# A change to a kernel

A Trainium2 kernel in Tile. Each change is traced through the code before it is run; then its result is given, and at the end why.

## The inputs

From the reference program:

~~~python
D_MODEL = 2048
BATCH = 1
SEQ = 128
DEPTH = 2
DEC_BATCH = 1
DEC_SEQ = 128
PAST_LEN = 128
GRID_W = 64
A_WIDTH = 1024
A_HEADS = 8
A_DK = A_WIDTH // A_HEADS
A_DV = A_WIDTH // A_HEADS
B_WIDTH = 1024
B_GROUPS = 4
B_CHUNK = 128
C_GROUPS = 4
SCAN_CHUNK = 64
D_FF = 5632
CONV_W = 3
N_HGRN_LAYERS = (DEPTH + 1) // 2
IN_WIDTH_0 = 5 * A_WIDTH + 2 * B_WIDTH
IN_SPLITS = (A_WIDTH, 2 * A_WIDTH, 3 * A_WIDTH, 4 * A_WIDTH, 5 * A_WIDTH, 5 * A_WIDTH + B_WIDTH)
EPS = 1e-6
kernel_name = 'hybrid_hgrn2_gmlp_fnet_convffn_diffusion_step'
_first_inputs = setup_inputs
_narrow_inputs = setup_inputs
~~~

The reference program's inputs, by name, type and shape:

~~~text
x_prompt: float32 [1, 128, 2048]
x_sample: float32 [1, 128, 2048]
state_l0_hgrn: float32 [1, 2, 8, 128, 128]
c: float32 [1, 2048]
c_ctx: float32 [2048]
mod_w_0: float32 [2048, 12288]
mod_b_0: float32 [12288]
norm1_0: float32 [2048]
w_in_0: float32 [2048, 7168]
hgrn_lb: float32 [2, 2, 1024]
hgrn_gnorm_0: float32 [128]
gmlp_vnorm_0: float32 [1024]
gmlp_ws_0: float32 [4, 128, 128]
gmlp_bs_0: float32 [4, 128]
w_out_0: float32 [2048, 2048]
norm2_0: float32 [2048]
ffn_up_0: float32 [2048, 11264]
ffn_conv_w_0: float32 [3, 11264]
ffn_conv_b_0: float32 [11264]
ffn_down_0: float32 [5632, 2048]
mod_w_1: float32 [2048, 12288]
mod_b_1: float32 [12288]
norm1_1: float32 [2048]
w_out_1: float32 [2048, 2048]
norm2_1: float32 [2048]
ffn_up_1: float32 [2048, 11264]
ffn_conv_w_1: float32 [3, 11264]
ffn_conv_b_1: float32 [11264]
ffn_down_1: float32 [5632, 2048]
final_norm: float32 [2048]
~~~

## The kernel

This version passes the check below. Parts that the changes do not touch are left out, as marked.

~~~python
from collections import deque
from contextlib import ExitStack
import numpy as np
import concourse.bass as bass
import concourse.tile as tile
from concourse import mybir
from concourse._compat import with_exitstack
# ... lines 8 to 13 stand in the diff
P = 128
D = 2048
KD = D // P
T = 256
HEADS = 8
FF = 5632
NFT = FF // P
# ... lines 21 to 33 stand in the diff
C_LB = C_MODB + 2 * 96
C_GN = C_LB + 32
C_VN = C_GN + 1
N_CST = C_VN + 8
# ... lines 38 to 52 stand in the diff
        self.units.append([ap, len(steps), None, pool, len(self.order[pool])])
        self.order[pool].append(u)
        for s in steps:
            s["u"] = u
            self.steps.append(s)
    def call(self, fn):
        self.steps.append(dict(kind="call", fn=fn))
    def run(self):
        nc = self.nc
        todo = [s for s in self.steps if s["kind"] == "main"]
        state = dict(split=0, dma=0)
# ... lines 64 to 73 stand in the diff
            self.units[s["u"]][1] -= 1
            loads()
        def split_next():
            s = todo[state["split"]]
            if s["u"] >= state["dma"]:
                return False
            raw = self.units[s["u"]][2]
            wh = self.hl_pool.tile([P, 2, 512], F32R, tag="wh", name="wh")
# ... lines 82 to 95 stand in the diff
            if s["kind"] == "call":
                s["fn"]()
            elif s["kind"] == "ahead":
                while state["split"] < done + s["n"] and split_next():
                    pass
            elif s["kind"] == "raw":
                loaded(s)
                s["fn"](self.units[s["u"]][2])
                used(s)
# ... lines 105 to 120 stand in the diff
                done += 1
# ... lines 122 to 128 stand in the diff
                f = q.popleft()
                if f is None:
                    break
                f()
    def flush(self):
        while self.bg or self.tails:
            self.some()
        self.hurry()
    def hurry(self):
        while self.soon:
            self.soon.popleft()()
    def until(self, flag):
        while flag not in self.flags:
            assert self.bg or self.tails, flag
            self.some()
    def flag(self, name, queue=None):
        (self.bg if queue is None else queue).append(lambda: self.flags.add(name))
@with_exitstack
def backbone_kernel(ctx: ExitStack, tc: tile.TileContext, a: dict):
    nc = tc.nc
    const = ctx.enter_context(tc.tile_pool(name="const", bufs=1))
    raw_pool = ctx.enter_context(tc.tile_pool(name="raw", bufs=RAW_BUFS))
    hl_pool = ctx.enter_context(tc.tile_pool(name="hl", bufs=HL_BUFS))
    tmp = ctx.enter_context(tc.tile_pool(name="tmp", bufs=2))
    acc_pool = ctx.enter_context(tc.tile_pool(name="acc", bufs=ACC_BUFS, space=PSUM))
    misc_pool = ctx.enter_context(tc.tile_pool(name="misc", bufs=MISC_BUFS, space=PSUM))
    mod_pool = ctx.enter_context(tc.tile_pool(name="modacc", bufs=1, space=PSUM))
    phase = ExitStack()
    def mod_bank():
        return mod_pool.tile([P, 512], F32, tag="modacc", name="modacc")
    def misc():
        return misc_pool.tile([P, 512], F32, tag="misc", name="misc")
    def acc():
        return acc_pool.tile([P, 512], F32, tag="acc", name="acc")
    X = const.tile([P, KD, T], F32, name="X")
    H = const.tile([P, KD, 512], F32R, name="H")
    held = {}
    late = {}
    cst = const.tile([P, N_CST], F32, name="cst")
# ... lines 168 to 180 stand in the diff
        return held["G0"][:, i]
    def vec(c, n=1):
        return cst[:, c : c + n]
    def setup():
        early = st.pools["early"]
        cond = early.tile([P, 2, KD], F32, tag="cond", name="cond", bufs=1)
        nc.sync.dma_start(out=cond, in_=a["cond"])
        nc.sync.dma_start(out=cst, in_=a["cst"])
        nc.sync.dma_start(out=ident, in_=a["ident"])
        for i in range(4):
# ... lines 191 to 198 stand in the diff
        nc.vector.tensor_max(out=top, in0=raw_lb[:, :, 0], in1=raw_lb[:, :, 1])
        for j in range(2):
            nc.vector.tensor_sub(out=lbt[:, j], in0=raw_lb[:, :, j], in1=top)
        nc.scalar.activation(out=lbt, in_=lbt, func=AF.Exp)
        nc.vector.tensor_add(out=top, in0=lbt[:, 0], in1=lbt[:, 1])
        nc.vector.reciprocal(out=top, in_=top)
        nc.vector.tensor_mul(out=lb[:, 0], in0=lbt[:, 0], in1=top)
        nc.vector.tensor_scalar(
            out=lb[:, 1], in0=lb[:, 0], scalar1=-1.0, scalar2=1.0, op0=ALU.mult, op1=ALU.add
        )
        for g in range(2):
            nc.scalar.activation(out=cs[:, :, 3 + 4 * g], in_=cond[:, g], func=AF.Silu)
        for i in range(4):
            sq = early.tile([P, 4 * T], F32, tag="xsq", name="xsq", bufs=1)
            x4 = X[:, 4 * i : 4 * i + 4].rearrange("p k t -> p (k t)")
# ... lines 214 to 223 left out
    def setup_mixers(pool):
# ... lines 225 to 228 left out
        nc.gpsimd.tensor_copy(out=t, in_=mx["cmask"])
        t = mx["zeros"] = pool.tile([P, P], F32R, tag="zeros", name="zeros")
        nc.gpsimd.tensor_scalar(out=t, in0=ident, scalar1=0.0, scalar2=None, op0=ALU.mult)
        t = mx["starts"] = pool.tile([P, T], F32, tag="starts", name="starts")
# ... lines 233 to 239 stand in the diff
            for c in range(n):
                cc = slice(c * P, (c + 1) * P)
                nc.tensor.transpose(col[:, cc], ms[:, cc], ident)
            store(col[:, : n * P].rearrange("p (c j r) -> p r c j", j=4, r=32)[:, 0:rows])
        st.soon.append(close)
    def mod_first(kt0, n):
        ps = []
        width = n * P
        per = 2048 // width
        steps = KD // per
        def store(col):
            out = mods[:, 0:2, :, kt0 : kt0 + n]
            for g in range(2):
                nc.vector.tensor_reduce(
                    out=out[:, :, g], in_=col[:, 4 * g : 4 * g + 2], op=ALU.add, axis=mybir.AxisListType.X
                )
            bias = vec(C_MODB, 32).rearrange("p (s k) -> p s k", s=2)[:, :, kt0 : kt0 + n]
            for g in range(2):
                nc.vector.tensor_tensor(out=out[:, :, g], in0=out[:, :, g], in1=bias, op=ALU.add)
        def unit(s, u):
            def fn(raw):
                if s == 0 and u == 0:
                    ps.append(mod_bank())
                for k in range(per):
                    j = k % 4
                    nc.tensor.matmul(
                        ps[0][32 * j : 32 * j + 32, :width],
                        lhsT=cs[:, per * u + k, 3 - s : 35 - s],
                        rhs=raw[:, width * k : width * (k + 1)],
                        start=(s == 0 and u == 0 and k < 4),
                        stop=(s == 1 and u == steps - 1 and k >= per - 4),
                    )
                if s == 1 and u == steps - 1:
                    mod_close(ps[0], n, 8, store)
            return fn
        i0 = kt0 * 2
        for s in range(2):
            for u in range(steps):
                yield a["mod0"][i0 + s * steps + u], [dict(kind="raw", fn=unit(s, u))]
# ... lines 279 to 352 stand in the diff
    mod_todo = deque(mod_units())
    mod_rate = [0.0, 0.0]
# ... lines 355 to 361 stand in the diff
    def share_mods():
        mod_rate[1] += mod_rate[0]
        while mod_rate[1] >= 1.0:
            mod_rate[1] -= 1.0
            put_mod()
    stat = {}
    def add_square(t):
        if t == 0:
            stat["late"] = []
        if t >= 12:
            sq = late["pool"].tile([P, T], F32, tag="sq4", name="sq4", bufs=4)
            nc.scalar.activation(out=sq, in_=X[:, t], func=AF.Square)
            stat["late"].append(sq)
            return
        sq = tmp.tile([P, T], F32, tag="sq", name="sq")
        nc.gpsimd.tensor_tensor(out=sq, in0=X[:, t], in1=X[:, t], op=ALU.mult)
        if t == 0:
            nc.gpsimd.tensor_copy(out=ssum, in_=sq)
        else:
            nc.gpsimd.tensor_tensor(out=ssum, in0=ssum, in1=sq, op=ALU.add)
    def rsqrt_mean(sums, n, width):
        v = tmp.tile([P, width], F32, tag=f"rv{width}", name="rv")
        y = tmp.tile([P, width], F32, tag=f"ry{width}", name="ry")
        r = tmp.tile([P, width], F32, tag=f"rr{width}", name="rr")
        nc.vector.tensor_scalar(
            out=v, in0=sums, scalar1=1.0 / n, scalar2=EPS, op0=ALU.mult, op1=ALU.add
# ... lines 388 to 390 left out
        nc.vector.scalar_tensor_tensor(
            out=r, in0=y, scalar=-0.5, in1=y, op0=ALU.mult, op1=ALU.mult
        )
        nc.vector.tensor_mul(out=r, in0=r, in1=v)
        nc.vector.scalar_tensor_tensor(out=r, in0=r, scalar=1.5, in1=y, op0=ALU.add, op1=ALU.mult)
        return r
    def spread(r):
        out = []
        for g in range(r.shape[1]):
            d = tmp.tile([P, P], F32, tag="rd", name="rd", bufs=4)
            nc.vector.tensor_scalar_mul(d, ones, r[:, g : g + 1])
            out.append(d)
        return out
    def across(ps, spreads):
        for g, d in enumerate(spreads):
            nc.tensor.matmul(ps[:, g * P : (g + 1) * P], lhsT=d, rhs=ident, start=True, stop=True)
    def sum_tokens(x, first, last):
        if first:
            stat["ps"] = misc()
        for g in range(2):
            nc.tensor.matmul(
# ... lines 412 to 414 left out
                start=(first and g == 0),
                stop=(last and g == 1),
                skip_group_check=True,
            )
    def norm_rows():
        d = spread(rsqrt_mean(stat["ps"][:, 0:2], D, 2))
        def rows():
            ps = misc()
            across(ps, d)
            nc.scalar.copy(out=rstd, in_=ps[:, 0:T])
        return rows
    def set_amul(gain, sec, k0=0, n=KD):
        nc.vector.scalar_tensor_tensor(
            out=amul[:, :, k0 : k0 + n],
            in0=mods[:, sec, :, k0 : k0 + n],
            scalar=1.0,
            in1=vec(gain + k0, n).unsqueeze(1).to_broadcast([P, 2, n]),
            op0=ALU.add,
            op1=ALU.mult,
        )
    def put_norm(gain, sec=None, ahead=HL_BUFS):
        rows = []
# ... lines 437 to 442 stand in the diff
                sum_tokens(x, i == 0, i == len(parts) - 1)
            rows.append(norm_rows())
        for _ in range(FILL[0]):
            put_mod()
        st.steps.append(dict(kind="ahead", n=ahead))
        st.call(sums)
# ... lines 449 to 454 stand in the diff
        nc.vector.tensor_tensor(
            out=out[:, n : 2 * n], in0=src, in1=out[:, 0:n].bitcast(F32), op=ALU.subtract
# ... lines 457 to 475 stand in the diff
        def pre(kts):
            while len(made) < min(upto, kts[0] + 6):
                make_h(len(made), shift)
                made.append(0)
        return pre
    HI, LO = slice(0, T), slice(T, 512)
    def t_products(ps, wh, wl, rhs, kts, first, last):
        for j in range(4):
            b, jj = divmod(j, 2)
            c = slice(j * P, (j + 1) * P)
            for i, kt in enumerate(kts):
                for n, (w, xs) in enumerate(((wh, HI), (wh, LO), (wl, HI))):
                    nc.tensor.matmul(
                        ps[b][:, jj * T : (jj + 1) * T],
                        lhsT=w[:, i, c],
                        rhs=rhs(kt)[:, xs],
                        start=(kt == first and n == 0 and jj == 0),
                        stop=(kt == last and n == 2 and jj == 1),
                        skip_group_check=True,
                    )
    def n_products(ps, wh, wl, rhs, kts, first, last):
        for g in range(2):
            hi, lo = slice(g * P, (g + 1) * P), slice(T + g * P, T + (g + 1) * P)
            for i, kt in enumerate(kts):
                for n, (xs, w) in enumerate(((hi, wh), (hi, wl), (lo, wh))):
                    nc.tensor.matmul(
                        ps[g][:, :],
                        lhsT=rhs(kt)[:, xs],
                        rhs=w[:, i, :],
                        start=(kt == first and n == 0),
                        stop=(kt == last and n == 2),
                    )
    def put_unit(ap, kt0, first, last, products, rhs, ps, end, pre=None):
        steps = []
        for half in range(ap.shape[-1] // 1024):
            kts = (kt0 + 2 * half, kt0 + 2 * half + 1)
            def fn(wh, wl, kts=kts):
                if kts[0] == first:
# ... lines 514 to 522 left out
    def put_group(weight, index, nk, products, rhs, end, pre=None, after=None):
        ps = []
# ... lines 525 to 531 left out
    def put_mixers():
# ... lines 533 to 535 left out
            def tile(*args, **kw):
                return held["mixers"].tile(*args, **{"bufs": 1, **kw})
# ... lines 538 to 547 left out
        def store(out, ps, spill, func, queue=st.bg, front=False):
# ... lines 549 to 560 left out
        def end_z(pair):
            def end(ps, spill=None):
# ... lines 563 to 587 left out
        def end_t(name, block, func):
            def end(ps, spill=None):
# ... lines 590 to 595 left out
        def end_v(block):
            def end(ps, spill=None):
# ... lines 598 to 610 left out
        def queue_head(pair, hh, pt):
# ... lines 612 to 616 left out
            scale = float(P) ** -0.5
# ... lines 618 to 625 left out
            def scan():
# ... lines 627 to 629 left out
                for d in range(2):
                    step = 1 if d == 0 else -1
# ... lines 632 to 639 left out
            def diffs():
                Dt, E = alloc("D", [P, 2, T]), alloc("E", [P, 2, T])
                for d in range(2):
                    b = chunks(t["B"][:, d])
                    ref, end = (31, 32)[d], (63, 0)[d]
# ... lines 645 to 662 left out
                nc.gpsimd.tensor_tensor(out=t["D"], in0=K, in1=t["D"], op=ALU.mult)
# ... lines 664 to 672 left out
            def scores():
                ps, kt = misc(), misc()
                nc.tensor.matmul(ps[:, :], lhsT=mx["zeros"], rhs=H[:, 0], start=True, stop=True)
                for g in range(2):
                    for d in range(2):
                        s = slice(g * P, (g + 1) * P)
                        nc.tensor.transpose(kt[:, part(g, d)], t["E"][:, d, s], ident)
                        for ch in range(2):
                            o0 = 64 * ch
                            e, l = (0, 32) if d == 0 else (32, 0)
                            for j0, jn, i0 in ((0, 64, l), (e, 32, e)):
                                j0, i0 = o0 + j0, o0 + i0
                                nc.tensor.matmul(
# ... lines 686 to 690 left out
                                    skip_group_check=True,
# ... lines 692 to 694 left out
            def states():
# ... lines 696 to 707 left out
                for d in range(2):
                    end = (63, 0)[d]
                    first, second = 64 * d + end, 64 * (1 - d) + end
# ... lines 711 to 729 left out
            def outputs():
                o = misc()
                for g in range(2):
# ... lines 733 to 741 left out
                    for i, (r, lhsT, rhs) in enumerate(seq):
                        nc.tensor.matmul(
# ... lines 744 to 748 left out
                            skip_group_check=True,
# ... lines 750 to 760 left out
            def squares():
                if hh == 0:
                    pt["ps"] = misc()
                for g in range(2):
                    nc.tensor.matmul(
# ... lines 766 to 770 left out
                        skip_group_check=True,
                    )
            def sums():
                pt["r"] = rsqrt_mean(pt["ps"][:, 0:4], P, 4)
                pt["d"] = spread(pt["r"])
            def rows():
# ... lines 777 to 795 left out
        def end_vb(block):
            def end(ps, spill=None):
# ... lines 798 to 816 left out
                def mix(i):
                    m = misc()
                    gi = 2 * block + i
# ... lines 820 to 850 left out
        order = []
# ... lines 852 to 857 left out
        spill = const.tile([P, N_SPILL, 2, 512], F32, tag="g0", name="spill")
        pss = [[] for _ in range(N_SPILL)]
        def to_spill(i, first):
            def end(ps):
                for b in range(2):
                    if first:
                        nc.scalar.copy(out=spill[:, i, b], in_=ps[b])
                    else:
                        nc.vector.tensor_tensor(
                            out=spill[:, i, b], in0=ps[b], in1=spill[:, i, b], op=ALU.add
                        )
            return end
        kt0 = 0
        for s, n in enumerate(CHUNKS):
            final = s == len(CHUNKS) - 1
            waiting = deque() if final else deque(mod_first(kt0 + n, CHUNKS[s + 1]))
            every = -(-len(waiting) // (N_SPILL - 2))
            if final:
                st.call(begin)
            for i in range(N_SPILL):
                products, end = order[i]
                done = (
                    (lambda ps, i=i, end=end: end(ps, spill[:, i])) if final else to_spill(i, s == 0)
# ... lines 881 to 884 left out
                put_unit(ap, kt0, kt0, kt0 + n - 1, products, hk, pss[i], done)
                for _ in range(every):
                    if waiting:
                        st.unit(*waiting.popleft(), pool="early")
                        if not waiting:
                            st.call(lambda k=kt0 + n, m=CHUNKS[s + 1]: st.soon.extend(stage_h(k, m)))
# ... lines 891 to 894 left out
        st.call(open_g0)
        for i in range(N_SPILL, len(order)):
            products, end = order[i]
            put_group(a["w_in"], 4 * i, KD, products, hk, end)
    def stage_h(kt0, n):
        out = [lambda: set_amul(C_N1[0], 1, kt0, n)]
        return out + [lambda kt=kt: make_h(kt, 0) for kt in range(kt0, kt0 + n)]
# ... lines 902 to 907 stand in the diff
                        s = slice(g * P, (g + 1) * P)
                        z = ps[j // 2][:, (j % 2) * T + g * P : (j % 2) * T + (g + 1) * P]
                        nc.vector.scalar_tensor_tensor(
                            out=X[:, t, s],
                            in0=z,
                            scalar=mods[:, sec, g, t : t + 1],
                            in1=X[:, t, s],
                            op0=ALU.mult,
                            op1=ALU.add,
# ... lines 917 to 919 left out
            put_group(
                weight,
                base + cg * (nk // 4),
                nk,
                t_products,
                rhs,
                end,
                None,
# ... lines 928 to 965 stand in the diff
        pre = pre_h(6 * layer + 3)
        for part, nt in enumerate(CUTS):
            for gi in range(nt // 2):
                def end(ps, gi=gi, tile0=tile0):
# ... lines 970 to 985 stand in the diff
                    a["up"][layer],
                    base_up,
                    KD,
                    t_products,
                    hk,
                    end,
                    pre if part == 0 and gi == 0 else None,
                )
                base_up += 4
            put_mods_through(6 * layer + 5)
            put_projection(a["down"][layer], nt, g0, 6 * layer + 5, part == 2, base_down)
            base_down += nt
            tile0 += nt
# ... lines 999 to 1005 stand in the diff
            ps = acc()
            hi, lo = slice(g * P, (g + 1) * P), slice(T + g * P, T + (g + 1) * P)
            for k in range(4):
                for m, (xs, w) in enumerate(((hi, 0), (lo, 0), (hi, 1))):
# ... lines 1010 to 1020 stand in the diff
            nc.scalar.copy(out=ab[:, 257:512], in_=ps[:, 257:512])
            nc.vector.tensor_copy(out=a3[:, 0:1], in_=ps[:, 256:257])
            nc.vector.tensor_copy(out=a3[:, 1:P], in_=ps[:, 1:P])
            return ab, a3
        def stage2(n, ab, a3):
            cg, g = divmod(n, 2)
            y = misc()
            for i, (l, r, sgn) in enumerate(
                (
                    (ab[:, 0:128], ab[:, 256:384], 1),
                    (ab[:, 128:256], ab[:, 384:512], 1),
                    (a3, ab[:, 256:384], 2),
                    (ab[:, 128:256], ab[:, 384:512], 2),
                )
            ):
                c = slice(i * P, (i + 1) * P)
                nc.tensor.matmul(y[:, c], lhsT=l, rhs=late["pos"][:, 0], start=True, stop=False)
                nc.tensor.matmul(y[:, c], lhsT=r, rhs=late["pos"][:, sgn], start=False, stop=True)
            yv = y.rearrange("p (i n) -> p i n", i=4)
            out_h = held["G0"][:, 4 * cg : 4 * cg + 4, g * P : (g + 1) * P]
            nc.scalar.copy(out=out_h, in_=yv)
            nc.vector.tensor_tensor(
                out=held["G0"][:, 4 * cg : 4 * cg + 4, T + g * P : T + (g + 1) * P],
                in0=yv,
# ... lines 1045 to 1052 stand in the diff
            for n in range(9):
                now = stage1(n) if n < 8 else None
                for kt in range(2 * n + 4, min(KD, 2 * n + 6)):
                    make_h(kt, 6)
                if prev:
# ... lines 1058 to 1063 stand in the diff
                nc.vector.scalar_tensor_tensor(
                    out=X[:, kt], in0=X[:, kt], scalar=vec(C_FIN + kt), in1=rstd, op0=ALU.mult, op1=ALU.mult
                )
            else:
                nc.scalar.mul(X[:, kt], X[:, kt], vec(C_FIN + kt))
                nc.gpsimd.tensor_tensor(out=X[:, kt], in0=X[:, kt], in1=rstd, op=ALU.mult)
            if kt % 2 == 1:
                eng = nc.sync if kt % 4 == 1 else nc.scalar
                eng.dma_start(out=a["out_y"][:, kt - 1 : kt + 1], in_=X[:, kt - 1 : kt + 1])
    early = ExitStack()
    st.pools["early"] = early.enter_context(tc.tile_pool(name="early", bufs=EARLY_BUFS))
    setup()
    for n, (ap, steps) in enumerate(mod_first(0, CHUNKS[0])):
        st.unit(ap, steps, pool=("raw", "early")[n % 2])
    st.call(lambda: (st.soon.extend(stage_h(0, CHUNKS[0])), st.hurry()))
    mod_rate[0] = 1.0
    put_mixers()
    put_mods_through(2)
    def reload_x():
        st.flush()
        phase.close()
        open_late()
        nc.scalar.dma_start(out=X, in_=a["x"])
    put_projection(a["w_out"][0], KD, g0, 2, True, after=reload_x)
    put_mods_through(4)
    put_norm(C_N2[0], 4)
    mod_rate[0] = 0.62
    put_ffn(0)
    put_mods_through(7)
    put_norm(C_N1[1], 7)
    put_fourier()
    put_mods_through(8)
    put_projection(a["w_out"][1], KD, g0, 8, True)
    put_mods_through(10)
    put_norm(C_N2[1], 10)
    mod_rate[0] = 0.34
    put_ffn(1)
    put_norm(None, ahead=0)
    st.call(finish)
    st.run()
def _host(inputs):
    x = {k: np.asarray(v) for k, v in inputs.items()}
    def per_channel(v):
        return v.reshape(-1, P).T
    def units(w, order):
        k, n = w.shape[0], len(order)
        w = w[:, order].reshape(k // 512, 4, P, n // 512, 512)
        return np.ascontiguousarray(w.transpose(3, 0, 2, 1, 4)).reshape(-1, P, 2048)
# ... lines 1112 to 1115 left out
    cst.append(per_channel(x["final_norm"]))
    cst += [per_channel(x[f"mod_b_{l}"]) for l in range(2)]
    cw = []
    for l in range(2):
        taps = np.concatenate([x[f"ffn_conv_w_{l}"], x[f"ffn_conv_b_{l}"][None]], 0)
        cw.append(taps.reshape(4, 2 * NFT, P).transpose(2, 1, 0).reshape(P, -1))
    a["cw"] = np.concatenate(cw, 1)
    cst.append(x["hgrn_lb"].reshape(2, 2, HEADS, P).transpose(3, 0, 1, 2).reshape(P, 32))
# ... lines 1124 to 1129 stand in the diff
        [x[n][0].reshape(P, KD, P).transpose(2, 1, 0) for n in ("x_prompt", "x_sample")], 2
    )
    a["s0"] = x["state_l0_hgrn"][0].transpose(1, 2, 0, 3)
    a["wsT"] = x["gmlp_ws_0"].transpose(2, 0, 1)
    a["bs"] = np.broadcast_to(x["gmlp_bs_0"][None], (P, 4, P))
    plain = np.arange(D)
# ... lines 1136 to 1143 stand in the diff
            w = x["mod_w_0"][:, D * i + c0 : D * i + c0 + n * P].reshape(-1, 16 // n, P, n * P)
            mod.append(w.transpose(0, 2, 1, 3).reshape(-1, P, 2048))
        c0 += n * P
    a["mod0"] = np.concatenate(mod, 0)
    head = np.arange(P)
    def cols(base, tiles):
        return np.concatenate([base + P * t + head for t in tiles])
    A = 1024
    order = []
    for b in range(2):
        blk = range(4 * b, 4 * b + 4)
        def z(pair):
            hs = (2 * pair, 2 * pair + 1)
            return np.concatenate([cols(A, hs), cols(2 * A, hs)])
        order += [z(2 * b), cols(0, blk), cols(3 * A, blk)]
        rest = [z(2 * b + 1), cols(4 * A, blk)]
        order += rest if b == 0 else rest[::-1]
        order += [cols(5 * A, blk), cols(6 * A, blk)]
    a["w_in"] = units(x["w_in_0"], np.concatenate(order))
    rows = np.empty(D, np.int64)
    for t in range(8):
        rows[SLOT_A[t] * P : (SLOT_A[t] + 1) * P] = P * t + head
        rows[SLOT_B[t] * P : (SLOT_B[t] + 1) * P] = A + P * t + head
    p = np.arange(P)
    m = np.concatenate([p, P + p, np.where(p == 0, 256, 512 - p), 384 - p])
    rows1 = np.concatenate([512 * cg + m for cg in range(4)])
    a["w_out"] = np.stack(
        [units(x["w_out_0"][rows], plain), units(x["w_out_1"][rows1], plain)]
    )
    ups, downs = [], []
    for l in range(2):
        order = []
        for i in range(NFT // 2):
            order += [cols(0, (2 * i, 2 * i + 1)), cols(FF, (2 * i, 2 * i + 1))]
        ups.append(units(x[f"ffn_up_{l}"], np.concatenate(order)))
        w = x[f"ffn_down_{l}"]
        cuts = np.cumsum(CUTS[:-1]) * P
        downs.append(np.concatenate([units(v, plain) for v in np.split(w, cuts)]))
# ... lines 1182 to 1184 left out
    same = (j // 64) == (i // 64)
# ... lines 1186 to 1191 left out
    dft = np.concatenate([np.cos(ang), np.sin(ang)[:, 1:256]], 1).astype(np.float32)
# ... lines 1193 to 1214 left out
~~~

## The check

Each version is built for the chip and then run in the instruction-level simulator with its race detector on. The run must end, and the outputs must be finite and agree with the reference within bounds. A version can fail by a data race, a semaphore race, a deadlock, NaN or inf, wrong values, a read of memory that it has not written, or a refusal by the build. The simulator fills memory that was never written with NaN and refuses most reads of bytes that still belong to an earlier tile. Tile gives a tile its slot at its first write; tiles of one tag take their slots in the order in which the code first writes them, while other ready work may be reordered; a deadlock over slots is found when the kernel is built. The race detector takes semaphore waits and drains, with what follows from them, as order. Queue order serves between TensorE's matmuls and transposes, except in the row-tile case below; on another engine it does not order a compute instruction's write after an earlier compute instruction's read, whatever the distance. It also counts as data races, when nothing orders them, two engines on one PSUM bank and 32-partition quadrant, reads included; two matmuls from different row tiles of one tiling mode into one bank and quadrant; and two Pool instructions in which different Q7 cores both read or both write the same 16 partitions, the cores being counted from each operand's start partition. A wait on an engine's compute instruction covers its earlier compute instructions. Most reads of SBUF or PSUM bytes last written under another tensor's name are refused, padding included.

## Change 1, to the kernel above

~~~diff
--- before.py
+++ after.py
@@ -8,6 +8,7 @@
 F32 = mybir.dt.float32
 F32R = mybir.dt.float32r
 U8 = mybir.dt.uint8
+BF16 = mybir.dt.bfloat16
 AF = mybir.ActivationFunctionType
 ALU = mybir.AluOpType
 PSUM = bass.MemoryType.PSUM
@@ -21,13 +22,17 @@
 CUTS = (16, 16, 12)
 EPS = 1e-6
 N_SPILL = 7
+C_BUFS = 4
+ROWS_POOL = "rows"
+SCALE_DVE = {0, 1}
+AFFINE_DVE = set()
 CHUNKS = (2, 2, 4, 4, 4)
 RAW_BUFS = 4
 EARLY_BUFS = 4
-HL_BUFS = 4
+HL_BUFS = 3
 ACC_BUFS = 4
 FILL = (2, 2)
-DVE_MODS = set()
+DVE_MODS = {22,24,26,28,30,32,34,36,38,40,42,45,47}
 MISC_BUFS = 3
 C_N1, C_N2, C_FIN = (0, 32), (16, 48), 64
 C_MODB = 80
@@ -38,15 +43,18 @@
 SLOT_B = (0, 1, 2, 3, 12, 13, 14, 15)
 SLOT_A = (4, 5, 6, 7, 8, 9, 10, 11)
 class Stream:
-    def __init__(self, nc, raw_pool, hl_pool):
-        self.nc, self.hl_pool = nc, hl_pool
+    def __init__(self, tc, raw_pool, hl_pool):
+        self.tc, self.nc, self.hl_pool = tc, tc.nc, hl_pool
+        self.last_split = None
         self.pools = {"raw": raw_pool}
-        self.order = {"raw": [], "early": []}
+        self.bufs = {"raw": RAW_BUFS, "early": EARLY_BUFS, "rows": 1}
+        self.order = {p: [] for p in self.bufs}
         self.steps = []
         self.units = []
         self.bg = deque()
         self.tails = deque()
         self.soon = deque()
+        self.slow = deque()
         self.flags = set()
     def unit(self, ap, steps, pool="raw"):
         u = len(self.units)
@@ -64,10 +72,10 @@
         def loads():
             while state["dma"] < len(self.units):
                 u = self.units[state["dma"]]
-                before = u[4] - (RAW_BUFS if u[3] == "raw" else EARLY_BUFS)
+                before = u[4] - self.bufs[u[3]]
                 if before >= 0 and self.units[self.order[u[3]][before]][1]:
                     break
-                u[2] = self.pools[u[3]].tile([P, 2048], F32, tag=u[3], name=u[3])
+                u[2] = self.pools[u[3]].tile([P, 2048], F32, tag=u[3], name=u[3], bufs=self.bufs[u[3]])
                 nc.sync.dma_start(out=u[2][:, : u[0].shape[-1]], in_=u[0])
                 state["dma"] += 1
         def used(s):
@@ -82,14 +90,14 @@
             wl = self.hl_pool.tile([P, 2, 512], F32R, tag="wl", name="wl")
             r = raw[:, s["half"] * 1024 : (s["half"] + 1) * 1024].rearrange("p (k n) -> p k n", k=2)
             nc.scalar.copy(out=wh, in_=r)
-            nc.vector.tensor_tensor(out=wl, in0=r, in1=wh.bitcast(F32), op=ALU.subtract)
+            self.last_split = nc.vector.tensor_tensor(out=wl, in0=r, in1=wh.bitcast(F32), op=ALU.subtract).ins
             s["w"] = (wh, wl)
             state["split"] += 1
             used(s)
             return True
         def loaded(s):
             while s["u"] >= state["dma"]:
-                self.soon.popleft()()
+                self.next_slow() if self.slow else self.soon.popleft()()
         done = 0
         loads()
         for s in self.steps:
@@ -105,16 +113,16 @@
             elif s["kind"] == "pieces":
                 loaded(s)
                 pieces, end = s["fn"](self.units[s["u"]][2])
-                self.soon.extend(pieces[:-1])
-                self.soon.append(lambda f=pieces[-1], s=s: (f(), used(s)))
+                self.slow.extend(pieces[:-1])
+                self.slow.append(lambda f=pieces[-1], s=s: (f(), used(s)))
                 if end:
-                    self.soon.append(end)
+                    self.slow.append(end)
             else:
                 while state["split"] < min(len(todo), done + HL_BUFS) and split_next():
                     pass
                 while "w" not in s:
                     if not split_next():
-                        self.soon.popleft()()
+                        self.next_slow() if self.slow else self.soon.popleft()()
                 if s["pre"]:
                     s["pre"]()
                 s["fn"](*s.pop("w"))
@@ -122,7 +130,18 @@
                 for _ in range(1 + (len(self.soon) > 3)):
                     if self.soon:
                         self.soon.popleft()()
+                if self.slow:
+                    self.next_slow()
                 self.some()
+    def next_slow(self):
+        with self.tc.issue_after(self.last_split):
+            self.slow.popleft()()
+    def finish_slow(self):
+        while self.slow:
+            self.next_slow()
+    def need(self, flag):
+        while flag not in self.flags and (self.slow or self.soon):
+            self.next_slow() if self.slow else self.soon.popleft()()
     def some(self):
         for q in (self.tails, self.bg):
             while q:
@@ -168,13 +187,12 @@
     mods = const.tile([P, 12, 2, KD], F32, name="mods")
     amul = const.tile([P, 2, KD], F32, name="amul")
     cs = const.tile([P, KD, 35], F32, name="cs")
-    unit = const.tile([P, 40], F32, name="unit")
     ident = const.tile([P, P], F32, name="ident")
     ones = const.tile([P, P], F32, name="ones")
     lb = const.tile([P, 2, 2, HEADS], F32, name="lb")
     ssum = const.tile([P, T], F32, name="ssum")
     rstd = const.tile([P, T], F32, name="rstd")
-    st = Stream(nc, raw_pool, hl_pool)
+    st = Stream(tc, raw_pool, hl_pool)
     def open_g0():
         held["G0"] = const.tile([P, 16, 512], F32R, tag="g0", name="G0")
     def g0(i):
@@ -191,8 +209,6 @@
             nc.sync.dma_start(out=X[:, 4 * i : 4 * i + 4], in_=a["x"][:, 4 * i : 4 * i + 4])
         nc.gpsimd.memset(cs, 0.0)
         nc.gpsimd.memset(ones, 1.0)
-        nc.gpsimd.memset(unit, 0.0)
-        nc.gpsimd.memset(unit[:, 8:9], 1.0)
         raw_lb = vec(C_LB, 32).rearrange("p (d j h) -> p d j h", d=2, j=2)
         top = early.tile([P, 2, HEADS], F32, tag="lbtop", name="top", bufs=1)
         lbt = early.tile([P, 2, 2, HEADS], F32, tag="lbt", name="lbt", bufs=1)
@@ -233,7 +249,7 @@
         nc.gpsimd.memset(t, 1.0)
         nc.gpsimd.memset(t.rearrange("p (c t) -> p c t", t=64)[:, :, 0:1], 0.0)
     def mod_close(ps, n, rows, store):
-        ms = tmp.tile([P, 512], F32, tag="ms", name="ms")
+        ms = tmp.tile([P, 512], F32, tag="ms", name="ms", bufs=1)
         nc.scalar.copy(out=ms[:, : n * P], in_=ps[:, : n * P])
         def close():
             col = misc()
@@ -279,74 +295,78 @@
     def mod_section(s):
         ps = []
         begun = set()
+        on_pe = [cg for cg in range(4) if 4 * s + cg not in DVE_MODS]
         left = [4]
-        def add(j, w, x, last=False):
-            if not ps:
-                ps.append(mod_bank())
-            nc.tensor.matmul(
-                ps[0][32 * j : 32 * j + 32, :],
-                lhsT=w,
-                rhs=x,
-                start=j not in begun,
-                stop=last,
-                skip_group_check=True,
-            )
-            begun.add(j)
-        def done():
-            left[0] -= 1
+        half = []
+        def done(n=1):
+            left[0] -= n
             if not left[0]:
-                mod_close(ps[0], 4, 8, store)
+                if half:
+                    nc.vector.tensor_tensor(out=mods[:, s], in0=mods[:, s], in1=half[0], op=ALU.add)
+                nc.vector.tensor_tensor(
+                    out=mods[:, s],
+                    in0=mods[:, s],
+                    in1=vec(C_MODB + 16 * s, 16).unsqueeze(1).to_broadcast([P, 2, KD]),
+                    op=ALU.add,
+                )
+                st.flags.add(("mods", s))
         def store(col):
-            out = mods[:, s].rearrange("p g (r c) -> p (g r) c", c=4)
-            nc.vector.tensor_reduce(out=out, in_=col, op=ALU.add, axis=mybir.AxisListType.X)
-            nc.vector.tensor_tensor(
-                out=mods[:, s],
-                in0=mods[:, s],
-                in1=vec(C_MODB + 16 * s, 16).unsqueeze(1).to_broadcast([P, 2, KD]),
-                op=ALU.add,
-            )
-        def on_pe(cg, u):
+            for cg in on_pe:
+                nc.vector.tensor_reduce(
+                    out=mods[:, s, :, 4 * cg : 4 * cg + 4],
+                    in_=col[:, cg : cg + 5 : 4],
+                    op=ALU.add,
+                    axis=mybir.AxisListType.X,
+                )
+            done(len(on_pe))
+        def products(cg, u):
             def fn(raw):
+                if not ps:
+                    ps.append(mod_bank())
+                first, last = cg == on_pe[0] and u == 0, cg == on_pe[-1] and u == 3
                 for j in range(4):
-                    w = cs[:, 4 * u + j, 3 - cg : 35 - cg]
-                    add(j, w, raw[:, 512 * j : 512 * j + 512], u == 3)
-                if u == 3:
-                    done()
+                    nc.tensor.matmul(
+                        ps[0][32 * j : 32 * j + 32, :],
+                        lhsT=cs[:, 4 * u + j, 3 - cg : 35 - cg],
+                        rhs=raw[:, 512 * j : 512 * j + 512],
+                        start=first,
+                        stop=last,
+                    )
+                if last:
+                    mod_close(ps[0], 4, 8, store)
             return fn
-        def on_dve(cg, u, acc):
-            def piece(raw, k):
-                if not acc:
-                    acc.append(tmp.tile([P, 2, 512], F32, tag="macc", name="macc", bufs=2))
-                w = raw[:, 512 * k : 512 * k + 512]
+        def sums(cg, u):
+            def row(raw, g, h):
+                if not half:
+                    half.append(tmp.tile([P, 2, KD], F32, tag="half", name="half"))
+                    nc.gpsimd.memset(half[0], 0.0)
+                k = slice(1024 * h, 1024 * h + 1024)
+                junk = late["pool"].tile([P, 1024], BF16, tag="junk", name="junk", bufs=1)
+                nc.vector.scalar_tensor_tensor(
+                    out=junk,
+                    in0=raw[:, k],
+                    scalar=1.0,
+                    in1=late["rows"][:, g, k],
+                    op0=ALU.mult,
+                    op1=ALU.mult,
+                    accum_out=(mods[:, s], half[0])[h][:, g, 4 * cg + u : 4 * cg + u + 1],
+                )
+            def two(raw, h):
                 for g in range(2):
-                    o, c = acc[0][:, g], cs[:, 4 * u + k, 3 + 4 * g : 4 + 4 * g]
-                    if u == 0 and k == 0:
-                        nc.vector.tensor_scalar_mul(o, w, c)
-                    else:
-                        nc.vector.scalar_tensor_tensor(
-                            out=o, in0=w, scalar=c, in1=o, op0=ALU.mult, op1=ALU.add
-                        )
-            def finish():
-                for g in range(2):
-                    r = 4 * g + cg
-                    add(2 * (cg % 2) + g, unit[:, 8 - r : 40 - r], acc[0][:, g], True)
-                done()
+                    row(raw, g, h)
             def fn(raw):
-                out = [lambda k=k: piece(raw, k) for k in range(4)]
-                return out, finish if u == 3 else None
+                return [lambda h=h: two(raw, h) for h in range(2)], done if u == 3 else None
             return fn
-        for cg in range(4):
-            acc = []
-            dve = 4 * s + cg in DVE_MODS
-            for u in range(4):
-                f = dict(kind="pieces", fn=on_dve(cg, u, acc)) if dve else dict(kind="raw", fn=on_pe(cg, u))
-                yield s, a["mod"][16 * (s - 2) + 4 * cg + u], f
-    def split_half(raw, h):
-        w = [late["pool"].tile([P, 2, 512], F32R, tag=t, name=t) for t in ("mh", "ml")]
-        r = raw[:, h * 1024 : (h + 1) * 1024].rearrange("p (k n) -> p k n", k=2)
-        nc.scalar.copy(out=w[0], in_=r)
-        nc.vector.tensor_tensor(out=w[1], in0=r, in1=w[0].bitcast(F32), op=ALU.subtract)
-        return w
+        pe = [(cg, u) for cg in on_pe for u in range(4)]
+        dve = [(cg, u) for cg in range(4) if cg not in on_pe for u in range(4)]
+        place = [((i + 1) / len(x), x is pe, c) for x in (pe, dve) for i, c in enumerate(x)]
+        for _, array, (cg, u) in sorted(place):
+            kind, f = ("raw", products) if array else ("pieces", sums)
+            yield s, a["mod"][16 * (s - 2) + 4 * cg + u], dict(kind=kind, fn=f(cg, u))
+    def cond_rows():
+        rows = late["rows"] = late["pool"].tile([P, 2, D], F32, tag="wide", name="rows", bufs=1)
+        nc.sync.dma_start(out=rows, in_=a["crow"].partition_broadcast(P))
+        nc.scalar.activation(out=rows, in_=rows, func=AF.Silu)
     def mod_units():
         for s in range(2, 12):
             yield from mod_section(s)
@@ -355,7 +375,7 @@
     def put_mod():
         if mod_todo:
             _, ap, step = mod_todo.popleft()
-            st.unit(ap, [step])
+            st.unit(ap, [step], pool="raw" if step["kind"] == "raw" else ROWS_POOL)
     def put_mods_through(s):
         while mod_todo and mod_todo[0][0] <= s:
             put_mod()
@@ -437,6 +457,8 @@
         def sums():
             st.flush()
             if sec is not None:
+                st.need(("mods", sec - 1))
+                st.need(("mods", sec))
                 set_amul(gain, sec)
             parts = [ssum] + stat["late"]
             for i, x in enumerate(parts):
@@ -449,6 +471,9 @@
         for _ in range(FILL[1]):
             put_mod()
         st.call(lambda: rows[0]())
+    def split_pair(out, src):
+        nc.scalar.copy(out=out[:, 0], in_=src)
+        nc.vector.tensor_tensor(out=out[:, 1], in0=src, in1=out[:, 0].bitcast(F32), op=ALU.subtract)
     def split(out, src):
         n = src.shape[-1]
         nc.scalar.copy(out=out[:, 0:n], in_=src)
@@ -457,19 +482,18 @@
         )
     def make_h(kt, shift):
         h = tmp.tile([P, T], F32, tag="h", name="h")
-        (nc.vector if kt < 2 else nc.gpsimd).tensor_tensor(
+        (nc.vector if kt in SCALE_DVE else nc.gpsimd).tensor_tensor(
             out=h, in0=X[:, kt], in1=rstd, op=ALU.mult
         )
         for g in range(2):
             s = slice(g * P, (g + 1) * P)
-            nc.vector.tensor_scalar(
-                out=h[:, s],
-                in0=h[:, s],
-                scalar1=amul[:, g, kt : kt + 1],
-                scalar2=mods[:, shift, g, kt : kt + 1],
-                op0=ALU.mult,
-                op1=ALU.add,
-            )
+            by, on = amul[:, g, kt : kt + 1], mods[:, shift, g, kt : kt + 1]
+            if kt in AFFINE_DVE:
+                nc.vector.tensor_scalar(
+                    out=h[:, s], in0=h[:, s], scalar1=by, scalar2=on, op0=ALU.mult, op1=ALU.add
+                )
+            else:
+                nc.scalar.activation(out=h[:, s], in_=h[:, s], func=AF.Identity, scale=by, bias=on)
         split(H[:, kt], h)
     def pre_h(shift, upto=KD):
         made = []
@@ -902,6 +926,7 @@
     def put_projection(weight, nk, rhs, sec, square, base=0, after=None):
         for cg in range(4):
             def end(ps, cg=cg):
+                st.need(("mods", sec))
                 for j in range(4):
                     t = 4 * cg + j
                     for g in range(2):
@@ -928,38 +953,35 @@
                 after if cg == 0 else None,
             )
     def open_late():
-        late["pool"] = ctx.enter_context(tc.tile_pool(name="late", bufs=2))
+        late["pool"] = st.pools["rows"] = ctx.enter_context(tc.tile_pool(name="late", bufs=2))
         late["cw"] = late["pool"].tile([P, 2 * 88 * 4], F32, name="cw", bufs=1)
         nc.sync.dma_start(out=late["cw"], in_=a["cw"])
         late["pos"] = late["pool"].tile([P, 3, P], F32, name="pos", bufs=1)
         nc.sync.dma_start(out=late["pos"], in_=a["pos"])
+        cond_rows()
+        late["zs"] = deque()
+        for i in range(3):
+            z = late["pool"].tile([P, 2, 260], F32, name=f"z{i}", bufs=1)
+            nc.gpsimd.memset(z, 0.0)
+            late["zs"].append(z)
     def put_ffn(layer):
         cw0 = layer * 88 * 4
         def tap(c):
             return late["cw"][:, c : c + 1]
         def conv(z, ft):
-            c = late["pool"].tile([P, T], F32, tag="c", name="c", bufs=5)
+            c = late["pool"].tile([P, 260], F32, tag="c", name="c", bufs=C_BUFS)
             w = cw0 + 4 * ft
-            nc.scalar.activation(out=c, in_=z, func=AF.Identity, scale=tap(w + 1), bias=tap(w + 3))
-            views = [
-                (c[:, 0:P], z[:, 0:P], P),
-                (
-                    c[:, P:T].rearrange("p (r t) -> p r t", r=2),
-                    z[:, P:T].rearrange("p (r t) -> p r t", r=2),
-                    64,
-                ),
-            ]
-            for co, zi, n in views:
-                for i, to, of in ((0, slice(1, n), slice(0, n - 1)), (2, slice(0, n - 1), slice(1, n))):
-                    nc.vector.scalar_tensor_tensor(
-                        out=co[..., to],
-                        in0=zi[..., of],
-                        scalar=tap(w + i),
-                        in1=co[..., to],
-                        op0=ALU.mult,
-                        op1=ALU.add,
-                    )
+            o = c[:, 0:258]
+            nc.scalar.activation(
+                out=o, in_=z[:, 1:259], func=AF.Identity, scale=tap(w + 1), bias=tap(w + 3)
+            )
+            for i in (0, 2):
+                nc.vector.scalar_tensor_tensor(
+                    out=o, in0=z[:, i : i + 258], scalar=tap(w + i), in1=o, op0=ALU.mult, op1=ALU.add
+                )
             return c
+        def rows_of(x, first):
+            return x[:, first : first + 130].rearrange("p (r t) -> p r t", t=65)[:, :, 0:64]
         base_up = 0
         base_down = 0
         tile0 = 0
@@ -970,16 +992,31 @@
                     st.flush()
                     zs, cv = [], {}
                     for b in range(2):
-                        z = late["pool"].tile([P, 2, T], F32, tag="z", name="z", bufs=3)
-                        nc.scalar.copy(out=z.rearrange("p j t -> p (j t)"), in_=ps[b])
+                        z = late["zs"][0]
+                        late["zs"].rotate(-1)
+                        y = ps[b].rearrange("p (j t) -> p j t", j=2)
+                        nc.scalar.copy(out=z[:, :, 1:129], in_=y[:, :, 0:P])
+                        for j in range(2):
+                            nc.scalar.copy(
+                                out=rows_of(z[:, j], 130), in_=y[:, j, P:T].rearrange("p (r t) -> p r t", r=2)
+                            )
                         zs += [z[:, 0], z[:, 1]]
                     def task(j):
                         cv[j] = conv(zs[j], tile0 + 2 * gi + j % 2 + (NFT if j >= 2 else 0))
                     def gate(j):
-                        sg = late["pool"].tile([P, T], F32, tag="sg", name="sg", bufs=2)
-                        nc.scalar.activation(out=sg, in_=cv[j], func=AF.Silu)
-                        nc.gpsimd.tensor_tensor(out=sg, in0=sg, in1=cv[j + 2], op=ALU.mult)
-                        split(g0(2 * gi + j), sg)
+                        sg = late["pool"].tile([P, 260], F32, tag="sg", name="sg", bufs=2)
+                        y = late["pool"].tile([P, T], F32, tag="y", name="y", bufs=2)
+                        nc.scalar.activation(out=sg[:, 0:258], in_=cv[j][:, 0:258], func=AF.Silu)
+                        nc.gpsimd.tensor_tensor(
+                            out=y[:, 0:P], in0=sg[:, 0:P], in1=cv[j + 2][:, 0:P], op=ALU.mult
+                        )
+                        nc.gpsimd.tensor_tensor(
+                            out=y[:, P:T].rearrange("p (r t) -> p r t", r=2),
+                            in0=rows_of(sg, 129),
+                            in1=rows_of(cv[j + 2], 129),
+                            op=ALU.mult,
+                        )
+                        split(g0(2 * gi + j), y)
                     for f, j in ((task, 0), (task, 2), (gate, 0), (task, 1), (task, 3), (gate, 1)):
                         st.bg.extend((lambda f=f, j=j: f(j), None))
                 put_group(
@@ -999,7 +1036,9 @@
     def put_fourier():
         d = []
         def dft(raw):
-            d.extend(split_half(raw, h) for h in range(2))
+            d.append(late["pool"].tile([P, 2, 4, 512], F32R, tag="wide", name="dft", bufs=1))
+            split_pair(d[0], raw.rearrange("p (k n) -> p k n", k=4))
+        st.call(st.finish_slow)
         st.unit(a["dft"], [dict(kind="raw", fn=dft)])
         def stage1(n):
             cg, g = divmod(n, 2)
@@ -1010,11 +1049,11 @@
                     nc.tensor.matmul(
                         ps[:, :],
                         lhsT=H[:, 4 * cg + k, xs],
-                        rhs=d[k // 2][w][:, k % 2],
+                        rhs=d[0][:, w, k],
                         start=(k == 0 and m == 0),
                         stop=(k == 3 and m == 2),
                     )
-            ab = late["pool"].tile([P, 512], F32, tag="z", name="ab", bufs=3)
+            ab = abs_[n % 4]
             a3 = late["pool"].tile([P, P], F32, tag="a3", name="a3")
             nc.scalar.copy(out=ab[:, 0:256], in_=ps[:, 0:256])
             nc.gpsimd.memset(ab[:, 256:257], 0.0)
@@ -1045,8 +1084,11 @@
                 in1=out_h.bitcast(F32),
                 op=ALU.subtract,
             )
+        abs_ = []
         def fn():
             st.flush()
+            four = late["pool"].tile([P, 4, 512], F32, tag="rows", name="ab", bufs=1)
+            abs_.extend(four[:, i] for i in range(4))
             prev = None
             for kt in range(4):
                 make_h(kt, 6)
@@ -1058,6 +1100,7 @@
                     stage2(n - 1, *prev)
                 prev = now
         st.call(fn)
+        st.call(cond_rows)
     def finish():
         for kt in range(KD):
             if kt % 3 < 2:
@@ -1124,6 +1167,7 @@
     cst.append(x["hgrn_gnorm_0"].reshape(P, 1))
     cst.append(per_channel(x["gmlp_vnorm_0"]))
     a["cond"] = np.stack([per_channel(x["c_ctx"]), per_channel(x["c"][0])], 1)
+    a["crow"] = np.concatenate([x["c_ctx"], x["c"][0]])[None]
     a["cst"] = np.concatenate(cst, 1)
     assert a["cst"].shape == (P, N_CST)
     a["x"] = np.concatenate(
@@ -1136,8 +1180,12 @@
     mod = []
     for l in range(2):
         w = x[f"mod_w_{l}"]
-        mod += [units(w[:, D * i : D * (i + 1)], plain) for i in range(6)]
-    a["mod"] = np.concatenate(mod[2:], 0)
+        for i in range(6):
+            for cg in range(4):
+                v = w[:, D * i + 512 * cg : D * i + 512 * cg + 512]
+                rows = 4 * (6 * l + i) + cg in DVE_MODS
+                mod.append(v.T.reshape(4, P, D) if rows else units(v, np.arange(512)))
+    a["mod"] = np.concatenate(mod[8:], 0)
     mod, c0 = [], 0
     for n in CHUNKS:
         for i in range(2):
~~~

### Trace

Step 1. Hunks in order.
- Constants: HL_BUFS goes 4→3, DVE_MODS is filled from 22 up, and C_BUFS, ROWS_POOL and SCALE_DVE are new.
- Stream: it gains a "rows" unit pool with `bufs` 1, a `slow` queue, `last_split`, `next_slow`, `finish_slow` and `need`. Pieces move from `soon` to `slow`.
- The `unit` tile and its memsets go; `ms` falls to one buffer.
- mod_section: array products on "modacc", row sums on VectorE into `mods` and `half`, with scratch `junk` in bf16.
- cond_rows: tag "wide", [P,2,2048] F32, 16 KiB, one buffer.
- put_mod chooses the pool. put_norm and put_projection call `need`.
- make_h: affine goes to ScalarE.
- open_late: allocates rows and three zeroed z tiles of [P,2,260]. The conv uses 258 columns.
- Fourier: dft halves go in one "wide" tile; `ab` becomes four slices of a tile with tag "rows"; cond_rows runs again afterwards.
- Host: crow is added and the DVE blocks of mod are transposed.

Step 2. Array sums. Section 8 has DVE indices 32 and 34, so `on_pe` is [1,3]. `first` holds at cg=1, u=0, where j=0..3 each start their own 32-partition output. Does a later cg wipe it? cg=3, u=0 has start False, so it accumulates. The cs window 3-cg puts the columns at rows cg and cg+4, the rest being zero. `col[:, cg : cg + 5 : 4]` takes exactly those rows. The flags agree with the Trainium skill's PSUM page, since each quadrant gets one first matmul.

Step 3. DVE sums. Unit u of cg holds outputs 128u.. on partitions, from `v.T.reshape(4,P,D)`. The accumulator column is 4*cg+u, which is the channel tile. h=0 goes to `mods`, h=1 to `half`, which is zeroed first, so the columns of array blocks add zero. `junk` is bf16 in SBUF and the accumulators are F32. `left` starts at 4: done(2) plus two times done() for section 8. The numbers close.

Step 4. Conv layout. z holds 1..128 prompt, 130..193 and 195..258 rows; 0, 129, 194 and 259 stay zero from the memset. Output k reads z[k], z[k+1], z[k+2], so prompt is 0..127 and rows are 129..192 and 194..257. `rows_of(sg,129)` picks 64 of each 65. The view ends at 259 of 260. No unwritten byte is read by the multiply; the Silu reads c up to 257, all written.

Step 5. make_h on ScalarE: scale and bias are [P,1] F32 operands, as the ScalarE page allows. The `amul` and `mods` columns are guarded by `need` for sec-1 and sec before set_amul.

Step 6. The tag "wide": rows, dft, rows again. Is a row sum traced between dft and the second cond_rows? `st.call(st.finish_slow)` stands before the dft unit, and no "pieces" step is put between it and `st.call(cond_rows)`. So old rows are finished before dft is written. That use is ordered. The second rows tile must wait for dft's release, which needs all stage1 matmuls up to n=7.

Step 7. The tag "rows" with one buffer: its users are row units loaded by `loads()` and `four` in fn. In which order are they first written? `loads()` writes by DMA as soon as `before = u[4] - self.bufs[u[3]]` names a unit whose count is zero. That count falls in the last piece: `(f(), used(s))`, and `used` calls `loads()`. So finish_slow's last piece itself allows the next row unit to load, before fn runs. The dft step's own `used(s)` calls `loads()` again, also before fn.

Step 8. Does the next row unit lie within reach? Units load in stream order. If the modulation stands at the end of section 7 when put_norm begins, section 8 is ordered by key ((i+1)/8, False for DVE): D,P,D,P. FILL takes D0,P0 and then D1,P1. After dft, put_mods_through(8) puts D2 directly next. dft is a raw unit; four raw units back is already used once the stream has reached it, so it is loaded, and D2 needs only D1 used. D2's DMA is then traced before `four`.
The rate of share_mods depends on put_group's left-out lines. If the modulation is further on, w_out units follow dft, with modulation units among them. RAW_BUFS 4 minus dft, freed by its own `used`, lets about four raw units load ahead, and at rate 0.62 a row unit of a half-DVE section is likely among what those reach. Only an exhausted or distant mod_todo would avoid it.

Step 9. What follows from D2 before `four`. Tiles of one tag get slots in order of first write, so `four` waits until D2's tile is released, which needs its row pieces. Those pieces are put after `st.call(cond_rows)`, so they read the second rows tile. That tile waits for dft's release, hence stage1(4..7). stage1(4) calls `acc()`; with ACC_BUFS 4 and n=0..3 holding all four banks (earlier users done), it waits for the release of one of them. Each of them is read by `nc.scalar.copy(out=ab[:, 0:256], in_=ps[:, 0:256])`, whose destination is a slice of `four`. That write waits for D2's release. The cycle: four → D2's pieces → rows → dft → stage1(4) → acc → four.

Step 10. Could reordering break it? Each link is a slot or data dependence, not a queue position. D2's pieces cannot use the old rows tile, since `late["rows"]` is rebound only at the second cond_rows, and D2's step comes after it. D2's DMA was already traced ahead. Nothing in fn calls finish_slow, and D2's pieces are not in `slow` then.

Step 11. Other places, briefly. Host crow is [1,4096] broadcast to [P,2,D]; the shape that `partition_broadcast` returns is not printed. Pool "rows" is absent from `pools` until open_late. The first DVE unit is index 50 of the modulation (section 5, third place), after the put_norm that follows the w_out projection, if share_mods does not run ahead; the deciding lines are left out. The SBUF total cannot be formed.

Step 12. Weighing. The arithmetic, the layouts and the PSUM flags hold on the printed lines. The shared single-buffer tag "rows" admits a look-ahead load in front of `four`, and the "wide" tag ties that load's readers to the end of the Fourier stage. This is independent of schedule and would be found when the kernel is built. The remaining doubts are refusals by shape and the unseen rate. The forecast is a deadlock over slots.

Verdict before the run: it deadlocks (chance of passing: 24 in 100).

### Result

The version deadlocked.

~~~text
DeadlockException: Deadlock detected!
Tile wh_15899 (needed by I-15901, InstTensorCopy from kernel.py::92) is waiting for a slot of tag 'wh' (without tag= or offset=, a tile's tag is its name) of pool 'hl' (bufs=3); all of that tag's slots are held by wh_15859, wh_15863, wh_15869.
Tile ab_15519 (needed by I-15559, InstMemset from kernel.py::1059) is waiting for a slot of tag 'rows' of pool 'late' (bufs=1); all of that tag's slots are held by rows_15508.
Tile rows_15856 (needed by I-15857, InstDMACopy from kernel.py::368) is waiting for a slot of tag 'wide' of pool 'late' (bufs=1); all of that tag's slots are held by dft_15514.
Tile raw_15999 (needed by I-16000, InstDMACopy from kernel.py::79) is waiting for a slot of tag 'raw' (without tag= or offset=, a tile's tag is its name) of pool 'raw' (bufs=4); all of that tag's slots are held by raw_15510, raw_15517, raw_15867, raw_15993.
Tile acc_15701 (needed by I-15702, InstMatmult from kernel.py::1049) is waiting for a slot of tag 'acc' (without tag= or offset=, a tile's tag is its name) of pool 'acc' (bufs=4); all of that tag's slots are held by acc_15544, acc_15575, acc_15617, acc_15659.
If the tiles on a line above must be live at the same time, raise bufs= for their tag or give some of them another tag.
  line 1256, in kernel: with tile.TileContext(nc) as tc:
~~~

## Trying a fix

Steps 7 to 9 found it: `ab_15519` waits for `rows_15508`, a unit loaded ahead, whose pieces need `rows_15856`; that waits for `dft_15514`, whose products need `acc_15701`. The repair must keep the next row unit from loading before the Fourier scratch; `loads()` can count it as a unit.

~~~diff
--- before.py
+++ after.py
@@ -1040,5 +1040,4 @@
             split_pair(d[0], raw.rearrange("p (k n) -> p k n", k=4))
         st.call(st.finish_slow)
-        st.unit(a["dft"], [dict(kind="raw", fn=dft)])
         def stage1(n):
             cg, g = divmod(n, 2)
@@ -1086,8 +1085,7 @@
             )
         abs_ = []
-        def fn():
+        def fn(raw):
             st.flush()
-            four = late["pool"].tile([P, 4, 512], F32, tag="rows", name="ab", bufs=1)
-            abs_.extend(four[:, i] for i in range(4))
+            abs_.extend(raw[:, 512 * i : 512 * i + 512] for i in range(4))
             prev = None
             for kt in range(4):
@@ -1100,5 +1098,5 @@
                     stage2(n - 1, *prev)
                 prev = now
-        st.call(fn)
+        st.unit(a["dft"], [dict(kind="raw", fn=dft), dict(kind="raw", fn=fn)], pool=ROWS_POOL)
         st.call(cond_rows)
     def finish():
~~~

The DFT matrix now loads into the single "rows" slot, is split into "wide", and its tile then serves as the four `ab` slices. The unit's count stays above zero until `fn` ends, so the next row unit loads only afterwards and the cycle loses its first link. No tile is added, so space does not grow. The risks are a different load order, and wrong values or races in later code that the deadlock hid. Chance of passing: 72 in 100.

The patched version passed the check.

The run confirms that the deadlock is gone and that space and values hold in the simulator; the patched version was not run on a chip. The patch cures the fault. It gives up loading the DFT matrix before the previous row unit is used, and row units ahead of the stage's end; `loads()` stops at the first unit that it may not load, so units behind these wait too. The "must" before the patch is too strong: a separate tag for the scratch, if space allows, would also break the circle.

## Why change 1 failed

When all slots of its tag are held, a tile waits until a tile holding one of them is released, and slots of one tag go in the order of first writes; the message and the check's text give both. A scratch tile outside the units' count is invisible to `loads()`, so a load may take the one slot first.

The earlier kernel took `ab` from tag "z" with three buffers and loaded every modulation unit after `mod_first` into "raw", so no load shared a tag with that scratch.

On a chip. The build stops while the instructions are being ordered, so no program exists and nothing reaches a chip.

The trace in hindsight. Steps 7 to 10 decided it. Step 11 is false where it puts the first DVE unit "after the put_norm that follows the w_out projection": sections 2 to 4 give 48 units, `FILL[0]` puts 48 and 49, and `FILL[1]` puts 50 inside that put_norm, unless units ran ahead. Step 8 guessed the modulation's position, since the lines of `put_group` are left out. The result settles that a row unit was loaded before `four`; its identity as D2 is not shown. The patched version settles the doubt over `partition_broadcast`, whose line it keeps, and shows that its tiles fit in SBUF.

To carry over. When a scratch tile is given the tag of a load pool, check whether look-ahead loads can take all of the tag's slots before it, and whether the readers of those loads wait on something that needs the scratch tile.
